# A change to a kernel

A Trainium2 kernel in raw Bass. Each change is traced through the code before it is run; then its result is given, and at the end why.

## The inputs

From the reference program:

~~~python
D_MODEL = 1024
BATCH = 1
SEQ = 256
DEPTH = 1
N_NSA_HEADS = 8
N_KV_HEADS = 2
GQA_GROUP = N_NSA_HEADS // N_KV_HEADS
HEAD_DIM = 64
NSA_WIDTH = N_NSA_HEADS * HEAD_DIM
KV_WIDTH = N_KV_HEADS * HEAD_DIM
N_BRANCHES = 3
N_GATES = N_BRANCHES * N_NSA_HEADS
CMP_BLOCK = 32
CMP_STRIDE = 16
CMP_HIDDEN = 4 * HEAD_DIM
SLC_BLOCK = 64
SLC_TOPK = 16
N_LOCAL_BLOCKS = 2
WINDOW = 512
Q_BLOCK = 128
GMLP_WIDTH = D_MODEL - NSA_WIDTH
N_GMLP_GROUPS = 8
GMLP_GROUP_DIM = GMLP_WIDTH // N_GMLP_GROUPS
GMLP_CHUNK = 128
IN_WIDTH = NSA_WIDTH + 6 * KV_WIDTH + N_GATES + 2 * GMLP_WIDTH
D_FF = ((8 * D_MODEL + 3 * 256 - 1) // (3 * 256)) * 256
N_BUCKETS = 32
REL_MAX_DISTANCE = 128
RMS_EPS = 1e-6
LN_EPS = 1e-5
gather_blocks = jax.vmap(jax.vmap(lambda blocks, ix: blocks[ix]))
CHUNK = 64
EPS = 1e-6
ATTN_HEADS = 16
Q_RANK = 256
KV_RANK = 128
IDX_HEADS = 16
IDX_DIM = 64
TOPK_MAX = 256
NUM_BUCKETS = 32
MAX_DISTANCE = 128
D_INNER = 2 * D_MODEL
SSD_HEADDIM = 64
SSD_GROUPS = 8
def setup_inputs(seed=0):
    out = dict(first_inputs(seed))
    for name, value in second_inputs(seed + 1).items():
        if name != "x":
            out[name + "_2"] = value
    return out
def setup_inputs(seed=0):
    import zlib
    import numpy as np
    out = dict(_drawn_inputs(seed))
    spreads = {}
    factors = {'cmp_pos_k': 8.0,
     'gmlp_ln_b': 6.46,
     'ada_b_2': 2.821,
     'pre_norm_mix_2': 3.737,
     'post_norm_mix_2': 6.491,
     'pre_norm_ffn_2': 4.632,
     'post_norm_ffn_2': 6.746,
     'q_norm_2': 8.0,
     'kv_norm_2': 8.0,
     'rel_bias_2': 7.071,
     'kidx_norm_2': 8.0,
     'conv_b_2': 8.0,
     'd_skip_2': 200.0,
     'ssd_norm_2': 6.615}
    for name, (base, spread) in spreads.items():
        noise = np.random.default_rng([zlib.crc32(name.encode()), seed]).standard_normal(out[name].shape)
        drawn = base * np.exp(spread * noise) if base else spread * noise
        out[name] = jnp.asarray(drawn.astype(out[name].dtype))
    for name, factor in factors.items():
        out[name] = (out[name] * factor).astype(out[name].dtype)
    return out
~~~

## The kernel

This version passes the check below. Parts that the changes do not touch are left out, as marked.

~~~python
from contextlib import ExitStack
import numpy as np
import concourse.bass as bass
from concourse import mybir
F32 = mybir.dt.float32
F32R = mybir.dt.float32r
BF16 = mybir.dt.bfloat16
I32 = mybir.dt.int32
ALU = mybir.AluOpType
ACT = mybir.ActivationFunctionType
AX = mybir.AxisListType
P = 128
S = 256
# ... lines 14 to 19 stand in the diff
KV1 = G1 * DH
NCMP, CSTRIDE, CBLOCK = 15, 16, 32
NCP = 16
# ... lines 23 to 34 left out
DI = 2048
KI = DI // P
# ... lines 37 to 39 left out
RING = 4
UNIT = 1024
AHEAD = 2
def shape_constants():
    r = np.arange(P)
    ident = np.eye(P, dtype=np.float32)
# ... lines 46 to 53 left out
    lo[16], hi[16] = 2.0e9, -2.0e9
    cols = np.zeros((P, 4), np.float32)
# ... lines 56 to 61 stand in the diff
        hot[max(b for b in range(32) if T5_FIRST[b] <= S - 1 - c), c] = 1.0
    return np.ascontiguousarray(mats, np.float32), hot
def at(i, per, const):
    return const if i is None else i * per + const
# ... lines 66 to 69 left out
def _emit(nc, ctx, a, out):
    def sem(name):
        return ctx.enter_context(nc.semaphore(name))
    def sb(name, shape, dt=F32, where=ctx):
        return where.enter_context(nc.sbuf_tensor(name, shape, dt))
    bank = [ctx.enter_context(nc.psum_tensor(f"bank{i}", [P, 512], F32)) for i in range(8)]
    bank3 = [b[:, :].rearrange("p (a n) -> p a n", a=2) for b in bank]
    w_raw = sb("w_raw", [P, RING, UNIT])
    w_hi = sb("w_hi", [P, RING, UNIT], F32R)
    w_lo = sb("w_lo", [P, RING, UNIT], F32R)
    h_hi = sb("h_hi", [P, KD, S], F32R)
    h_lo = sb("h_lo", [P, KD, S], F32R)
    ff_hi = sb("ff_hi", [P, KF, S], F32R)
    ff_lo = sb("ff_lo", [P, KF, S], F32R)
    xT = sb("xT", [P, KD, S])
    work = sb("work", [P, KD, S])
    mT = sb("mT", [P, KD, S])
# ... lines 87 to 97 stand in the diff
    p1 = ExitStack()
    x_tok = sb("x_tok", [P, TT, D], F32, p1)
    table1 = sb("table1", [32, H1], F32, p1)
    toep = sb("toep", [P, H1, TOEP], F32, p1)
    w_gates = sb("w_gates", [P, KD, 24], F32, p1)
# ... lines 103 to 122 left out
    hot = zu[:, :, :].rearrange("p t s -> p (t s)")[0:32, 0:2 * S]
    bias_row = wsT[:, :, :].rearrange("p g t -> p (g t)")[0:H1, 0:2 * S]
# ... lines 125 to 127 left out
    mix = x_tok[:, :, :].rearrange("p t d -> p (t d)").rearrange("p (k s) -> p k s", k=KD)
# ... lines 129 to 139 left out
    szT = sb("szT", [P, KI, S], F32, p2)
# ... lines 141 to 155 left out
    mT_flat = mT[:, :, :].rearrange("p k s -> p (k s)")
# ... lines 157 to 186 left out
    xsT = sb("xsT", [P, KI, S], F32, pb)
    x_dt = sb("x_dt", [P, TT, DI], F32, pb)
    bT = sb("bT", [P, NG, S], F32, pb)
    cT = sb("cT", [P, NG, S], F32, pb)
    cbm = var_sd[:, :, :].rearrange("p a s -> p (a s)")[:, 0:384]
    pb.close()
    p2.close()
    ud = work_flat[:, 0:512].rearrange("p (b t s) -> p b t s", b=2, t=2)
# ... lines 195 to 201 stand in the diff
            self.n, self.ks, self.reader = n, ks, reader
            self.u0, self.b0 = Stream.units, Stream.blocks
            self.act0, self.dve0 = Stream.act_blocks, Stream.dve_blocks
# ... lines 205 to 208 left out
    s_kc = Stream(1, (4, 4), "dve")
    s_in = Stream(8, (4, 4), "act")
    s_cmp = Stream(2, (4, 4, 4, 4), "act")
    s_wo = Stream(4, (4, 4), "act")
    s_gu = Stream(22, (4, 4), "pair")
    s_dn = Stream(4, (4, 4, 4, 4, 4, 2), "act")
# ... lines 215 to 222 left out
    s_os = Stream(4, (4, 4, 4, 4), "dve")
    s_wo2 = Stream(4, (4, 4), "act")
    s_gu2 = Stream(22, (4, 4), "pair")
    s_dn2 = Stream(4, (4, 4, 4, 4, 4, 2), "act")
# ... lines 227 to 229 left out
    act_read, dve_read = sem("act_read"), sem("dve_read")
    act_own, dve_own, pool_own = sem("act_own"), sem("dve_own"), sem("pool_own")
    consts_in, rows_in, x_in, hot_in = sem("consts_in"), sem("rows_in"), sem("x_in"), sem("hot_in")
# ... lines 233 to 237 left out
                                             sem("ssd_in"), sem("uv_in"))
    out_done = sem("out_done")
# ... lines 240 to 247 stand in the diff
    tblk_hi_ready, tblk_lo_ready = sem("tblk_hi_ready"), sem("tblk_lo_ready")
    hid_ready, kcvc_mm, kcvc_ready = sem("hid_ready"), sem("kcvc_mm"), sem("kcvc_ready")
# ... lines 250 to 269 left out
    xs_T, xs_ready, cb_mm, cb_ready, ud_ready, seg_mm, dec_ready, m_mat, y_mm, y_ready = (
        sem("xs_T"), sem("xs_ready"), sem("cb_mm"), sem("cb_ready"), sem("ud_ready"),
        sem("seg_mm"), sem("dec_ready"), sem("m_mat"), sem("y_mm"), sem("y_ready"))
    y_gain, y_hi, y_lo, mix2_ready = sem("y_gain"), sem("y_hi"), sem("y_lo"), sem("mix2_ready")
    out_T, out_act, out_ready = sem("out_T"), sem("out_act"), sem("out_ready")
    C_MIX, C_MIXP, C_FFN, C_FFNP, C_MIX2, C_MIXP2, C_FFN2, C_FFNP2, C_C = (8 * i for i in range(9))
# ... lines 276 to 281 stand in the diff
        def v(name):
            x = a[name]
            return (x if len(x.shape) == 1 else x.rearrange("a n -> (a n)")).rearrange(
                "(t p) -> t p", p=P)
        for c, name in ((C_MIX, "norm_mix_pre"), (C_MIXP, "norm_mix_post"), (C_FFN, "norm_ffn_pre"),
                        (C_FFNP, "norm_ffn_post"), (C_MIX2, "pre_norm_mix_2"),
                        (C_MIXP2, "post_norm_mix_2"), (C_FFN2, "pre_norm_ffn_2"),
                        (C_FFNP2, "post_norm_ffn_2"), (C_C, "c_2"), (C_SSD, "ssd_norm_2"),
                        (C_CONVB, "conv_b_2"), (C_QN, "q_norm_2")):
            x = v(name)
            yield rows[c:c + x.shape[0], 0, :], x
        ki = a["kidx_norm_2"].rearrange("(a n) -> a n", a=1)
        yield rows[C_KI:C_KI + 1, 0, 0:64], ki
        yield rows[C_KI:C_KI + 1, 0, 64:128], ki
        yield rows[:, 1, :], a["conv_w_2"].rearrange("w (t p) -> (w t) p", p=P)
        yield rows[0:48, 2, :], v("ada_b_2")
        yield rows[POS_K:POS_K + 16, 2, :], a["cmp_pos_k"][0].rearrange("(t a) d -> t (a d)", a=2)
        yield rows[POS_V:POS_V + 16, 2, :], a["cmp_pos_v"][0].rearrange("(t a) d -> t (a d)", a=2)
    n_rows_dma = 18
    w_in, w_in2 = a["w_in"][0], a["w_in_2"]
    TILES1 = [(h, qt) for hp in range(H1 // 2) for qt in range(TT) for h in (2 * hp, 2 * hp + 1)]
# ... lines 303 to 309 stand in the diff
                sp.wait_ge(hi_ready, at(i, per, u - RING + 1))
                sp.wait_ge(lo_ready, at(i, per, u - RING + 1))
            sp.dma_start(dst, src.rearrange("(k p) c -> p k c", p=P)).then_inc(landed[u % RING], 16)
        def load_block(st, b, w, c0, i=None, per=0, ci=0, ncol=256):
# ... lines 314 to 351 left out
        load_stream(s_gb, w_in2, 7664)
        load_stream(s_os, a["w_o_ssd_2"], 0)
# ... lines 354 to 372 stand in the diff
                       ).then_inc(gates_in, 16)
        for n, name in enumerate(("cmp_w2_k", "cmp_w2_v")):
# ... lines 375 to 381 left out
        for t, name in ((ln_g, "gmlp_ln_g"), (ln_b, "gmlp_ln_b")):
            pool.dma_start(t[:, :], bass.AP(a[name].tensor, 0, [[0, P], [1, GW]])).then_inc(ln_in, 16)
        pool.wait_ge(bias_ready, 1)
        pool.dma_start(bias_dram, bias_row[:, :]).then_inc(bias_out, 16)
        pool.wait_ge(bias_out, 16)
        pool.wait_ge(x_T, 2)
# ... lines 388 to 394 stand in the diff
                if c or i is not None:
                    pool.wait_ge(ada_used, at(i, per, 8 * c + 2 * j - 6))
                pool.dma_start(ada_raw[:, j, :].rearrange("p (k c) -> p k c", k=2),
                               ada[:, 2 * j:2 * j + 2, bass.ds(at(i, 512, 512 * c), 512)]
                               ).then_inc(ada_in[j], 16)
# ... lines 400 to 406 stand in the diff
        pool.dma_start(pos_i[:, S:S + TT], a["positions_2"][0].rearrange("(t p) -> p t", p=P),
                       allow_slow_non_contiguous=True).then_inc(pos_in, 16)
# ... lines 409 to 411 left out
        pool.dma_start(dt_bias[:, :], bass.AP(a["dt_bias_2"].tensor, 0, [[0, P], [1, HS]])).then_inc(ssd_in, 16)
        pool.dma_start(a_row[:, :], bass.AP(a["a_log_2"].tensor, 0, [[0, P], [1, HS]])).then_inc(ssd_in, 16)
# ... lines 414 to 421 left out
        pool.affine_select(out=pick[:, :], in_=pick[:, :], pattern=[[1, 16 * P]], compare_op=ALU.is_ge,
                           fill=0.0, base=0, channel_multiplier=-16).then_inc(pool_own, 1)
        pool.wait_ge(pool_own, 2)
        pool.affine_select(out=pick[:, :], in_=pick[:, :], pattern=[[-1, 16 * P]], compare_op=ALU.is_ge,
                           fill=0.0, base=15, channel_multiplier=16).then_inc(pick_ready, 1)
# ... lines 427 to 434 left out
    def _(act):
        own, done_units = [0], [0]
        def link(ins):
            own[0] += 1
            ins.then_inc(act_own, 1)
            act.wait_ge(act_own, own[0])
        def split(i, per, u, n=UNIT):
            act.wait_ge(landed[u % RING], at(i, 4 * per, 16 * (u // RING + 1)))
            if u >= RING:
                act.wait_ge(unit_used, at(i, per, u - RING + 1))
            act.activation(w_hi[:, u % RING, 0:n], w_raw[:, u % RING, 0:n], ACT.Copy).then_inc(hi_ready, 1)
# ... lines 446 to 449 left out
        def before_block(st, b):
            end = st.u0 + (b + 1) * len(st.ks)
            split_to(end + AHEAD)
            act.wait_ge(unit_used, end)
        def loop_block(st, b, i, blocks_per_turn=2):
            n = len(st.ks)
            for j in range(n):
                split(i, n * blocks_per_turn, st.u0 + b * n + AHEAD + j)
# ... lines 458 to 481 stand in the diff
                act.wait_ge(dve_read, at(i, 1, st.dve0))
                act.activation(silu_g[:, :, :], bank3[st.b0 % 2], ACT.Silu).then_inc(act_read, 1)
                for j in range(2):
                    split(i, 4, st.u0 + 4 + j)
                act.wait_ge(dve_read, at(i, 1, st.dve0 + 1))
# ... lines 487 to 501 stand in the diff
            src = bank3[(s_in.b0 + b) % 2]
            for g in range(G1):
                for half in range(2):
                    act.activation(kdup[64 * half:64 * half + 64, g, br, :],
                                   src[64 * g:64 * g + 64, 0, :], ACT.Copy)
            act.activation(v_tok[:, :, br * KV1:(br + 1) * KV1],
                           src[:, 1, :].rearrange("p (t d) -> p t d", t=TT), ACT.Copy
                           ).then_inc(act_read, 1)
        read_kv(0, 0)
        for b in (1, 2):
            before_block(s_in, b)
            act.activation(qT[:, 2 * b - 2:2 * b, :], bank3[(s_in.b0 + b) % 2], ACT.Copy,
                           scale=DH ** -0.5).then_inc(act_read, 1)
        read_kv(3, 1)
        for b in (4, 5):
            before_block(s_in, b)
            act.activation(gv[:, :, 256 * (b - 4):256 * (b - 3)], bank3[(s_in.b0 + b) % 2],
                           ACT.Gelu_apprx_tanh).then_inc(act_read, 1)
        for b in (6, 7):
            before_block(s_in, b)
            act.activation(zu[:, 2 * (b - 6):2 * (b - 5), :], bank3[(s_in.b0 + b) % 2],
                           ACT.Gelu_apprx_tanh).then_inc(act_read, 1)
# ... lines 524 to 533 left out
        act.activation(ln_st[:, :, 2:3], ln_st[:, :, 1:2], ACT.Sqrt).then_inc(ln_sd, 1)
        act.wait_ge(kcvc_mm, 1)
        act.activation(kc_dup[:, :], bank[6][:, 0:2 * NCMP], ACT.Copy)
        act.activation(vc[:, :, :], bank[6][0:NCMP, 128:256].rearrange("p (g d) -> p g d", g=2),
                       ACT.Copy).then_inc(kcvc_ready, 1)
        for n in range(len(TILES1) + 1):
            if n < len(TILES1):
                nk = P * (TILES1[n][1] + 1)
                act.wait_ge(max_ready, n + 1)
                for br, (c0, cn) in enumerate(((0, NCMP), (NCP, nk), (NCP + S, nk))):
                    ins = act.activation(probs[:, n % 2, c0:c0 + cn], probs[:, n % 2, c0:c0 + cn], ACT.Exp,
                                         bias=st1[:, n % 2, 0, br:br + 1],
                                         accum_out=st1[:, n % 2, 1, br:br + 1])
                ins.then_inc(exp_ready, 1)
            if n >= 1:
                m = n - 1
                half, qt = TILES1[m][0] % 2, TILES1[m][1]
# ... lines 551 to 553 left out
                act.activation(pT[0:NCMP, m % 2, 0, :], bank[4 + half][0:NCMP, P:2 * P], ACT.Copy)
                act.activation(pT[:, m % 2, 1:3 + 2 * qt, :],
# ... lines 556 to 576 stand in the diff
                if b == 0:
                    act.activation(junk[:, t, :], bank3[s_lat.b0 % 2][:, t, :], ACT.Square,
                                   accum_out=st2[:, t, 0:1])
                else:
                    act.activation(junk[:, 2 + t, 0:CKV], bank3[(s_lat.b0 + 1) % 2][:, t, 0:CKV], ACT.Square,
# ... lines 582 to 586 left out
        act.activation(st2[:, :, 6:9], st2[:, :, 3:6], ACT.Sqrt).then_inc(lat_sd, 1)
        act.wait_ge(qn_ready, 1)
        act.activation(ff_hi[:, 0:2, :], rn[:, :, :], ACT.Copy).then_inc(qn_hi, 1)
        for b in range(s_uq.n):
            before_block(s_uq, b)
            act.activation(uq[:, :, 2 * b:2 * b + 2].rearrange("p q h -> p h q"),
                           bank3[(s_uq.b0 + b) % 2], ACT.Copy, scale=CKV ** -0.5).then_inc(act_read, 1)
        for b in range(s_qi.n):
            before_block(s_qi, b)
            act.activation(qi[:, 2 * b:2 * b + 2, :], bank3[(s_qi.b0 + b) % 2], ACT.Copy
                           ).then_inc(act_read, 1)
# ... lines 598 to 611 left out
        for n in range(NTILE + 1):
            if n < NTILE:
                act.wait_ge(lt_max, n + 1)
                act.activation(p2buf[:, n % 2, :], bank[2 + n % 2][:, 0:S], ACT.Exp,
                               bias=st3[:, n % 2, 0:1], accum_out=st3[:, n % 2, 1:2]).then_inc(lt_exp, 1)
            if n >= 1:
# ... lines 618 to 621 left out
                act.activation(p2T[:, m % 2, :, :],
                               bank[4 + m % 2][:, 0:S].rearrange("p (k r) -> p k r", k=2),
                               ACT.Copy).then_inc(lt_pT, 1)
        for b in range(4):
            act.wait_ge(uv_mm, b + 1)
            act.activation(ff_hi[:, 8 + 2 * b:10 + 2 * b, :], bank3[2 + b], ACT.Copy).then_inc(uv_hi, 1)
        with act.Fori(0, s_ga.n // 2) as i:
            for b in range(2):
                loop_block(s_ga, b, i)
                act.activation(mT[:, bass.ds(at(i, 4, 2 * b), 2), :], bank3[(s_ga.b0 + b) % 2],
                               ACT.Sigmoid).then_inc(act_read, 1)
# ... lines 633 to 637 left out
        link(act.activation(dt_sc[:, 1, :, :], dt_sc[:, 1, :, :], ACT.Ln, bias=1.0))
        act.activation(a_row[:, :], a_row[:, :], ACT.Exp).then_inc(dt_b, 1)
        for b in range(s_xbc.n):
            split_to(s_xbc.u0 + (b + 1) * 2 + AHEAD)
            act.wait_ge(dve_read, s_xbc.dve0 + b + 1)
# ... lines 643 to 656 stand in the diff
            for b in range(2):
                loop_block(s_gb, b, i)
                act.activation(work[:, bass.ds(at(i, 4, 2 * b), 2), :], bank3[(s_gb.b0 + b) % 2],
                               ACT.Sigmoid).then_inc(act_read, 1)
# ... lines 661 to 684 stand in the diff
        def link(ins):
            own[0] += 1
            ins.then_inc(dve_own, 1)
            dve.wait_ge(dve_own, own[0])
        def lo_of(dst, src, hi):
            return dve.tensor_tensor(dst, src, hi.bitcast(F32), ALU.subtract)
        def split(i, per, u):
            r = u % RING
            dve.wait_ge(hi_ready, at(i, per, u + 1))
            lo_of(w_lo[:, r, :], w_raw[:, r, :], w_hi[:, r, :]).then_inc(lo_ready, 1)
# ... lines 695 to 698 left out
        def before_block(st, b):
            end = st.u0 + (b + 1) * len(st.ks)
            split_to(end + AHEAD)
            dve.wait_ge(unit_used, end)
        def end_loop(st):
            done_units[0] = st.u0 + st.n * len(st.ks) + AHEAD
        def follow(st):
            n = 2 * len(st.ks)
            with dve.Fori(0, st.n // 2) as i:
# ... lines 708 to 737 stand in the diff
                    split(i, 4, st.u0 + 2 + j)
# ... lines 739 to 742 left out
                dve.wait_ge(unit_used, at(i, 4, st.u0 + 4))
                dve.wait_ge(act_read, at(i, 1, st.act0 + 1))
                dve.tensor_tensor(ffv[:, :, :], silu_g[:, :, :], bank3[(st.b0 + 1) % 2], ALU.mult
                                  ).then_inc(dve_read, 1)
                dve.wait_ge(ff_hi_ready, at(i, 1, ff0 + 1))
# ... lines 748 to 768 stand in the diff
                tok = bank3[s_kc.b0 % 2][64 * g:64 * g + 64, n, :].rearrange("p (j t a) -> p t j a", t=8, a=2)
                for par in range(2):
                    rows64 = slice(64 * par, 64 * par + 64)
# ... lines 772 to 780 left out
        lo_of(tblk_lo[:, :, :, :], tblk[:, :, :, :], tblk_hi[:, :, :, :]).then_inc(tblk_lo_ready, 1)
# ... lines 782 to 784 left out
        dve.wait_ge(act_read, s_in.act0 + 6)
# ... lines 786 to 821 left out
        for n in range(len(TILES1) + 3):
# ... lines 823 to 849 left out
            if n >= 6 and (n - 6) % 4 == 0:
# ... lines 851 to 863 stand in the diff
                src = ada_raw[:, k // 2, (k % 2) * 512:(k % 2 + 1) * 512]
                if k % 2 == 0:
                    dve.wait_ge(ada_in[k // 2], at(i, 16, 16 * (c + 1)))
                if k == 0:
                    ins = dve.tensor_scalar(acc, src, c_silu[:, 0:1], None, ALU.mult)
                else:
                    dve.wait_ge(ada_used, at(i, 8, 8 * c + k))
# ... lines 871 to 874 left out
        multiply_pairs(s_gu, 0, extra=lambda i: modulate(i, 8, 1))
        dve.wait_ge(ada_mm, 1)
        link(dve.tensor_tensor(mod[:, :], bank[6][:, 0:48], cols[:, 2, ADA_B:ADA_B + 48], ALU.add))
        for n, (m0, c0, plus) in enumerate(((8, C_MIX2, 1.0), (16, C_MIXP2, 0.0), (32, C_FFN2, 1.0),
                                            (40, C_FFNP2, 0.0))):
            ins = dve.scalar_tensor_tensor(gains[:, n, :], mod[:, m0:m0 + 8], plus, cols[:, 0, c0:c0 + 8],
# ... lines 881 to 891 stand in the diff
        link(dve.tensor_copy(last_f[:, :], last_i[:, :]))
        link(dve.tensor_scalar(last_f[:, :], last_f[:, :], 64.0, None, ALU.add))
# ... lines 894 to 913 left out
        for n, count in enumerate((QR, CKV, 64)):
# ... lines 915 to 1011 left out
        for b in range(s_xbc.n):
            before_block(s_xbc, b)
            src = bank3[(s_xbc.b0 + b) % 2]
            dst = (xsT[:, 2 * b:2 * b + 2, :] if b < 8 else bT[:, 2 * b - 16:2 * b - 14, :] if b < 12
# ... lines 1016 to 1040 left out
        for h in range(HS + 2):
# ... lines 1042 to 1053 left out
            if h >= 3 and h % 2 == 1:
                i = (h - 3) // 2
                dve.wait_ge(y_mm, 2 * i + 2)
# ... lines 1057 to 1067 stand in the diff
        for b in range(s_os.n):
            before_block(s_os, b)
            if b == 0:
                dve.wait_ge(act_read, s_gb.act0 + s_gb.n)
            part = work[:, 2 * b:2 * b + 2, :]
            dve.tensor_tensor(part, bank3[(s_os.b0 + b) % 2], part, ALU.mult).then_inc(dve_read, 1)
            dve.wait_ge(dve_read, s_os.dve0 + b + 1)
# ... lines 1075 to 1094 stand in the diff
            b = st.b0 + n
            if i is None and n >= 2 or i is not None:
                for s, e0 in ((act_read, st.act0), (dve_read, st.dve0)):
                    if (st.reader == "act") == (s is act_read) and st.reader != "pair":
                        pe.wait_ge(s, at(i, 2, e0 + n - 1))
                if st.reader == "pair":
                    if n % 2 == 0:
                        pe.wait_ge(act_read, at(i, 1, st.act0 + n // 2))
                    else:
                        pe.wait_ge(dve_read, at(i, 1, st.dve0 + n // 2))
        def enter(st):
            if st.act0:
# ... lines 1107 to 1113 stand in the diff
            for nk in st.ks:
                pe.wait_ge(lo_ready, at(i, per, u + 1))
                hi = w_hi[:, u % RING, 0:nk * 256].rearrange("p (k c) -> p k c", k=nk)
# ... lines 1117 to 1122 stand in the diff
                            ins = pe.matmul(out_b[:, s, :], w[:, kk, c], x[:, k, :], start=first,
                                            stop=end and last and s == 1, skip_group_check=True)
                            first = False
                    k += 1
                ins.then_inc(unit_used, 1)
                u += 1
        def tm_block(st, n, x_hi, x_lo, ncol=256):
# ... lines 1130 to 1147 left out
        def kv_block(st, n):
# ... lines 1149 to 1151 left out
            for j in range(2):
# ... lines 1153 to 1156 left out
                for kk in range(4):
# ... lines 1158 to 1162 left out
                    for t in range(TT):
                        c = slice(t * P, t * P + P)
                        for w, x, last in ((hi, h_hi, False), (hi, h_lo, False), (lo, h_hi, True)):
# ... lines 1166 to 1201 stand in the diff
        fm_block(s_in, 2, h_hi, h_lo)
        kv_block(s_in, 3)
        tm_block(s_in, 4, h_hi, h_lo)
        tm_block(s_in, 5, h_hi, h_lo)
# ... lines 1206 to 1245 left out
        for half in range(2):
# ... lines 1247 to 1266 left out
        for n in range(len(TILES1) + 2):
            if n < len(TILES1):
                h, qt = TILES1[n]
                half, g, nk = h % 2, h // 4, P * (qt + 1)
# ... lines 1271 to 1279 left out
            if 1 <= n <= len(TILES1):
# ... lines 1281 to 1286 left out
                for br in range(2):
                    for kt in range(qt + 1):
                        c0 = (br * (qt + 1) + kt) * P
                        k0 = NCP + br * S + kt * P
                        ins = pe.transpose(bank[6][:, c0:c0 + P], probs[:, m % 2, k0:k0 + P], ident)
                ins.then_inc(pT_mm, 1)
            if n >= 2:
                m = n - 2
                h, qt = TILES1[m]
                half, g, hp = h % 2, h // 4, m // 4
# ... lines 1297 to 1301 left out
                for br in range(2):
                    for kt in range(qt + 1):
                        ins = pe.matmul(o, v_tok[:, kt, br * KV1 + 64 * g:br * KV1 + 64 * g + 64],
# ... lines 1305 to 1316 stand in the diff
                            start=True, stop=True)
        ins.then_inc(ada_mm, 1)
        pe.wait_ge(ff_lo_ready, 11)
# ... lines 1320 to 1326 stand in the diff
        pe.wait_ge(ssd_in, 80)
        for t in range(TT):
            for k in range(KD):
                ins = pe.matmul(bank[6][:, HS * t:HS * t + HS], work[:, k, t * P:(t + 1) * P],
# ... lines 1331 to 1349 left out
        for r in range(8):
# ... lines 1351 to 1353 left out
            for j in range(4):
                half, h = j // 2, 4 * r4 + 2 * (j % 2) + j // 2
# ... lines 1356 to 1396 left out
        for h in range(H2):
            half = h % 2
# ... lines 1399 to 1405 left out
        fm_stream(s_oa, ff_hi, ff_lo, k0=8)
# ... lines 1407 to 1419 left out
        for h in range(HS + 1):
# ... lines 1421 to 1438 left out
            if h >= 1:
                m = h - 1
                i, half = m // 2, m % 2
                pe.wait_ge(m_mat, m + 1)
                if half == 0 and i >= 2:
                    pe.wait_ge(y_ready, i - 1)
                r64 = slice(64 * half, 64 * half + 64)
                pe.matmul(bank[4 + i % 2][r64, 0:S], x_dt[:, 0, 64 * m:64 * m + 64], m_buf[:, m % 2, 0:S],
# ... lines 1447 to 1473 stand in the diff
    nc = bacc.Bacc("TRN2", target_bir_lowering=False, num_devices=1)
    mats, hot = shape_constants()
    arrays = {name: np.ascontiguousarray(x) for name, x in inputs.items()}
    arrays["shape_mats"], arrays["shape_hot"] = mats, hot
# ... lines 1478 to 1483 left out
~~~

## The check

Each version is built for the chip and then run in the instruction-level simulator with its race detector on. The run must end, and the outputs must be finite and agree with the reference within bounds. A version can fail by a data race, a semaphore race, a deadlock, NaN or inf, wrong values, a read of memory that it has not written, or a refusal by the build. The simulator fills memory that was never written with NaN and refuses most reads of bytes that still belong to an earlier tile.

## Change 1, to the kernel above

~~~diff
--- before.py
+++ after.py
@@ -14,6 +14,9 @@
 TT = S // P
 D = 1024
 KD = D // P
+CT = 2
+NCH = KD // CT
+RMS_EPS = 1.0e-6
 NEG = -1.0e30
 NEG_TAKEN = -3.0e38
 H1, G1, DH = 8, 2, 64
@@ -56,6 +59,7 @@
     cols[:, 0] = np.tile(lo, 4)
     cols[:, 1] = np.tile(hi, 4)
     cols[:, 2] = r >= CBLOCK - 1
+    cols[:, 3] = RMS_EPS
     mats = np.concatenate([ident, upper, tri, ones, tri, ident[::-1], cols], axis=1)
     hot = np.zeros((32, 2 * S), np.float32)
     for c in range(S):
@@ -87,11 +91,12 @@
     mats = sb("mats", [P, 6 * P + 4])
     ident, upper, tri, ones = (mats[:, i * P:(i + 1) * P] for i in range(4))
     tri_ones, tri_ones_tri, flip = mats[:, 2 * P:4 * P], mats[:, 2 * P:5 * P], mats[:, 5 * P:6 * P]
-    range_lo, range_hi, has_block = (mats[:, 6 * P + i:6 * P + i + 1] for i in range(3))
+    range_lo, range_hi, has_block, eps = (mats[:, 6 * P + i:6 * P + i + 1] for i in range(4))
     cols = sb("cols", [P, 3, P])
     rstd = sb("rstd", [P, S])
     var_sd = sb("var_sd", [P, 2, S])
-    var, sd = var_sd[:, 0, :], var_sd[:, 1, :]
+    sd = var_sd[:, 1, :]
+    warm = sb("warm", [P, 16])
     mod = sb("mod", [P, 48])
     gains = sb("gains", [P, 4, KD])
     c_silu = sb("c_silu", [P, KD])
@@ -195,7 +200,6 @@
     decay = work_flat[:, 512:1280].rearrange("p (b n) -> p b n", b=2)
     m_buf = work_flat[:, 1280:2048].rearrange("p (b n) -> p b n", b=2)
     out_tok = mT_flat.rearrange("p (t d) -> p t d", t=TT)
-    ysq = x_dt[:, :, :].rearrange("p t d -> p (t d)").rearrange("p (k s) -> p k s", k=KI)
     class Stream:
         units, blocks, act_blocks, dve_blocks = 0, 0, 0, 0
         def __init__(self, n, ks, reader):
@@ -240,8 +244,7 @@
     rows_T, cols_ready, x_T, x_act, x_dve = (sem("rows_T"), sem("cols_ready"), sem("x_T"),
                                              sem("x_act"), sem("x_dve"))
     bias_mm, bias_ready = sem("bias_mm"), sem("bias_ready")
-    sq_ready, ss_ready, var_ready, sd_ready = (sem("sq_ready"), sem("ss_ready"), sem("var_ready"),
-                                               sem("sd_ready"))
+    sq_ready, ss_ready, sd_ready = sem("sq_ready"), sem("ss_ready"), sem("sd_ready")
     h_ready, h_hi_ready, h_lo_ready = sem("h_ready"), sem("h_hi_ready"), sem("h_lo_ready")
     x_ready = sem("x_ready")
     gate_mm, gates_act, gates_ready = sem("gate_mm"), sem("gates_act"), sem("gates_ready")
@@ -276,6 +279,9 @@
     C_SSD, C_CONVB, C_QN, C_KI = 72, 88, 120, 122
     R_USED = (123, 128, 80)
     ADA_B, POS_K, POS_V = 0, 48, 64
+    SQ0 = (None, 0, 4, 8, 12, 16, 20, 28, 32, 36)
+    def chunk(c):
+        return slice(CT * c, CT * c + CT)
     def col(tile, c):
         return cols[:, tile, c:c + 1]
     def fill_rows():
@@ -303,7 +309,10 @@
     block = ctx.enter_context(nc.Block())
     @block.sync
     def _(sp):
-        sp.dma_start(x_tok[:, :, :], a["x"][0].rearrange("(t p) d -> p t d", p=P)).then_inc(x_in, 16)
+        for t in range(TT):
+            sp.dma_start(x_tok[:, t, :], a["x"][0, t * P:(t + 1) * P, :]).then_inc(x_in, 16)
+        for dst, src in list(fill_rows())[::2]:
+            sp.dma_start(dst, src).then_inc(rows_in, 16)
         def load(i, per, u, src, nk, ncol, part=None):
             dst = w_raw[:, u % RING, 0:nk * ncol].rearrange("p (k c) -> p k c", k=nk)
             if u >= RING:
@@ -354,19 +363,14 @@
         load_stream(s_wo2, a["w_out_2"], 0)
         load_pairs(s_gu2, a["w_ffn_in_2"], FF)
         load_stream(s_dn2, a["w_ffn_out_2"], 0)
-        for t in range(TT):
-            sp.wait_ge(out_act, t + 1)
-            sp.wait_ge(out_ready, t + 1)
-            sp.dma_start(out[0, t * P:(t + 1) * P, :], out_tok[:, t, :]).then_inc(out_done, 16)
-        sp.wait_ge(out_done, 16 * TT)
+        for half, ready in ((0, out_act), (1, out_ready)):
+            for t in range(TT):
+                sp.wait_ge(ready, t + 1)
+                c = slice(512 * half, 512 * half + 512)
+                sp.dma_start(out[0, t * P:(t + 1) * P, c], out_tok[:, t, c]).then_inc(out_done, 16)
+        sp.wait_ge(out_done, 2 * 16 * TT)
     @block.gpsimd
     def _(pool):
-        pool.dma_start(mats[:, :], a["shape_mats"]).then_inc(consts_in, 16)
-        n = 0
-        for dst, src in fill_rows():
-            pool.dma_start(dst, src).then_inc(rows_in, 16)
-            n += 1
-        assert n == n_rows_dma
         pool.dma_start(hot[:, :], a["shape_hot"]).then_inc(hot_in, 16)
         pool.dma_start(table1[:, :], a["rel_bias"]).then_inc(hot_in, 16)
         pool.dma_start(w_gates[:, :, :], w_in[:, 1280:1304].rearrange("(k p) c -> p k c", p=P)
@@ -388,7 +392,7 @@
         for h0, h1, dst in ((0, 5, hankel_a), (5, H1, hankel_b)):
             pool.dma_start(dst, bass.AP(bias_dram.tensor, h0 * 2 * S, [[1, P], [2 * S, h1 - h0], [1, TOEP]])
                            ).then_inc(toep_in, 16)
-        pool.wait_ge(x_ready, 1)
+        pool.wait_ge(x_ready, NCH)
         ada = a["ada_w_2"].rearrange("(k p) c -> p k c", p=P)
         def load_ada(i, per, c):
             for j in range(4):
@@ -400,7 +404,7 @@
         load_ada(None, 0, 0)
         with pool.Fori(0, 11) as i:
             load_ada(i, 8, 1)
-        pool.wait_ge(x_ready, 2)
+        pool.wait_ge(x_ready, 2 * NCH)
         pool.wait_ge(mod_ready, 1)
         pool.dma_start(kv_gain[:, :], bass.AP(a["kv_norm_2"].tensor, 0, [[0, P], [1, CKV]])).then_inc(lat_in, 16)
         pool.dma_start(pos_i[:, 0:S], bass.AP(a["positions_2"].tensor, 0, [[0, P], [1, S]])).then_inc(pos_in, 16)
@@ -458,24 +462,23 @@
             act.wait_ge(unit_used, at(i, n * blocks_per_turn, st.u0 + (b + 1) * n))
         def end_loop(st):
             done_units[0] = st.u0 + st.n * len(st.ks) + AHEAD
-        def square(n, ready, value, src):
-            act.wait_ge(ready, value)
-            act.activation(work[:, :, :], src, ACT.Square).then_inc(sq_ready, 1)
-        def root(n):
-            act.wait_ge(var_ready, n)
-            act.activation(sd, var, ACT.Sqrt).then_inc(sd_ready, 1)
-        def operand_hi(n):
-            act.wait_ge(h_ready, n)
-            act.activation(h_hi[:, :, :], work[:, :, :], ACT.Copy).then_inc(h_hi_ready, 1)
+        def square_x(m):
+            for c in range(NCH):
+                act.wait_ge(x_ready, NCH * (m - 1) + c + 1)
+                act.activation(work[:, chunk(c), :], xT[:, chunk(c), :], ACT.Square).then_inc(sq_ready, 1)
+        def root(n, count=D):
+            act.activation(warm[:, n:n + 1], eps, ACT.Sqrt)
+            act.wait_ge(ss_ready, n)
+            act.activation(sd, bank[7][:, 0:S], ACT.Sqrt, bias=eps, scale=1.0 / count).then_inc(sd_ready, 1)
+        def operand_hi(n, src, ready, base):
+            for c in range(NCH):
+                act.wait_ge(ready, base + c + 1)
+                act.activation(h_hi[:, chunk(c), :], src[:, chunk(c), :], ACT.Copy).then_inc(h_hi_ready, 1)
         def read_m(st):
-            with act.Fori(0, st.n // 2) as i:
-                for b in range(2):
-                    loop_block(st, b, i)
-                    ins = act.activation(mT[:, bass.ds(at(i, 4, 2 * b), 2), :],
-                                         bank3[(st.b0 + b) % 2], ACT.Copy)
-                    ins.then_inc(act_read, 1)
-            end_loop(st)
-            act.wait_ge(act_read, st.act0 + st.n)
+            for b in range(st.n):
+                before_block(st, b)
+                act.activation(work[:, chunk(b), :], bank3[(st.b0 + b) % 2], ACT.Square).then_inc(sq_ready, 1)
+                act.activation(mT[:, chunk(b), :], bank3[(st.b0 + b) % 2], ACT.Copy).then_inc(act_read, 1)
         def read_pairs(st):
             with act.Fori(0, st.n // 2) as i:
                 loop_block(st, 0, i)
@@ -487,15 +490,19 @@
                 act.activation(ff_hi[:, bass.ds(at(i, 2, 0), 2), :], ffv[:, :, :], ACT.Copy
                                ).then_inc(ff_hi_ready, 1)
             end_loop(st)
-        act.wait_ge(x_T, 1)
+        act.dma_start(mats[:, :], a["shape_mats"]).then_inc(consts_in, 16)
+        for dst, src in list(fill_rows())[1::2]:
+            act.dma_start(dst, src).then_inc(rows_in, 16)
         for j in (0, 1):
-            ins = act.activation(xT[:, 2 * j:2 * j + 2, :], bank3[2 + j], ACT.Copy)
-        ins.then_inc(x_act, 1)
-        act.wait_ge(x_act, 1)
-        square(1, x_dve, 1, xT[:, :, :])
+            act.wait_ge(x_T, j + 1)
+            act.activation(xT[:, chunk(j), :], bank3[2 + j], ACT.Copy)
+            act.activation(work[:, chunk(j), :], bank3[2 + j], ACT.Square).then_inc(sq_ready, 1)
+        for j in (2, 3):
+            act.wait_ge(x_dve, j - 1)
+            act.activation(work[:, chunk(j), :], xT[:, chunk(j), :], ACT.Square).then_inc(sq_ready, 1)
+        root(1)
         split_to(AHEAD)
-        root(1)
-        operand_hi(1)
+        operand_hi(1, work, h_ready, 0)
         split_to(s_kc.u0 + 2 + AHEAD)
         def read_kv(b, br):
             before_block(s_in, b)
@@ -556,21 +563,20 @@
                                bank[6][:, 0:2 * (qt + 1) * P].rearrange("p (k q) -> p k q", q=P),
                                ACT.Copy).then_inc(pT_ready, 1)
         act.wait_ge(att_ready, H1 // 2)
-        act.activation(h_hi[:, :, :], mix[:, :, :], ACT.Copy).then_inc(h_hi_ready, 1)
+        for c in range(NCH):
+            act.activation(h_hi[:, chunk(c), :], mix[:, chunk(c), :], ACT.Copy).then_inc(h_hi_ready, 1)
         read_m(s_wo)
-        square(2, act_read, s_wo.act0 + s_wo.n, mT[:, :, :])
         root(2)
-        square(3, x_ready, 1, xT[:, :, :])
+        square_x(1)
         root(3)
         act.activation(c_silu[:, :], cols[:, 0, C_C:C_C + KD], ACT.Silu).then_inc(c_ready, 1)
-        operand_hi(2)
+        operand_hi(3, work, h_ready, NCH)
         read_pairs(s_gu)
         read_m(s_dn)
-        square(4, act_read, s_dn.act0 + s_dn.n, mT[:, :, :])
         root(4)
-        square(5, x_ready, 2, xT[:, :, :])
+        square_x(2)
         root(5)
-        operand_hi(3)
+        operand_hi(4, work, h_ready, 2 * NCH)
         for b in range(2):
             before_block(s_lat, b)
             for t in range(TT):
@@ -643,14 +649,21 @@
             dst = (xsT[:, 2 * b:2 * b + 2, :] if b < 8 else bT[:, 2 * b - 16:2 * b - 14, :] if b < 12
                    else cT[:, 2 * b - 24:2 * b - 22, :])
             act.activation(dst, dst, ACT.Silu).then_inc(xbc_ready, 1)
+        def square_y(i):
+            act.wait_ge(y_ready, i + 1)
+            ins = act.activation(xsT[:, i, :], szT[:, i, :], ACT.Square)
+            if i % CT == CT - 1:
+                ins.then_inc(sq_ready, 1)
         for h in range(HS):
             act.wait_ge(seg_mm, h + 1)
             if h >= 2:
                 act.wait_ge(m_mat, h - 1)
             act.activation(decay[:, h % 2, :], bank[2 + h % 2][:, 0:384], ACT.Exp).then_inc(dec_ready, 1)
-        act.wait_ge(y_ready, KI)
-        act.activation(ysq, szT[:, :, :], ACT.Square).then_inc(sq_ready, 1)
-        root(6)
+            if h >= 4 and h % 2 == 0:
+                square_y((h - 4) // 2)
+        square_y(KI - 2)
+        square_y(KI - 1)
+        root(6, DI)
         act.wait_ge(y_gain, 1)
         act.activation(ff_hi[:, 0:KI, :], szT[:, :, :], ACT.Copy).then_inc(y_hi, 1)
         with act.Fori(0, s_gb.n // 2) as i:
@@ -661,24 +674,18 @@
         end_loop(s_gb)
         for b in range(s_os.n):
             split_to(s_os.u0 + (b + 1) * 4 + AHEAD)
-        act.wait_ge(mix2_ready, s_os.n)
-        act.activation(h_hi[:, :, :], mT[:, :, :], ACT.Copy).then_inc(h_hi_ready, 1)
+        operand_hi(5, mT, mix2_ready, 0)
         read_m(s_wo2)
-        square(7, act_read, s_wo2.act0 + s_wo2.n, mT[:, :, :])
         root(7)
-        square(8, x_ready, 3, xT[:, :, :])
+        square_x(3)
         root(8)
-        operand_hi(4)
+        operand_hi(6, work, h_ready, 3 * NCH)
         read_pairs(s_gu2)
-        for b in range(s_dn2.n):
-            before_block(s_dn2, b)
-            act.activation(mT[:, 2 * b:2 * b + 2, :], bank3[(s_dn2.b0 + b) % 2], ACT.Copy
-                           ).then_inc(act_read, 1)
-        square(9, act_read, s_dn2.act0 + s_dn2.n, mT[:, :, :])
+        read_m(s_dn2)
         root(9)
-        for j in range(2):
-            act.wait_ge(out_T, 2 * j + 1)
-            act.activation(out_tok[:, j, 0:512], bank[2 + 2 * j][:, :], ACT.Copy).then_inc(out_act, 1)
+        act.wait_ge(out_T, 1)
+        for t in range(TT):
+            act.activation(out_tok[:, t, 0:512], bank[2 + 2 * t][:, :], ACT.Copy).then_inc(out_act, 1)
     @block.vector
     def _(dve):
         own, done_units = [0], [0]
@@ -708,30 +715,33 @@
                 for j in range(n):
                     split(i, n, st.u0 + AHEAD + j)
             end_loop(st)
-        def variance(n, count=D):
-            dve.wait_ge(ss_ready, n)
-            dve.tensor_scalar(var, bank[7][:, 0:S], 1.0 / count, 1e-6, ALU.mult, ALU.add
-                              ).then_inc(var_ready, 1)
+        def rstd_of(n):
             dve.wait_ge(sd_ready, n)
             link(dve.reciprocal(rstd[:, :], sd))
-        def pre_norm(gain, shift=None):
-            for k in range(KD):
-                ins = dve.scalar_tensor_tensor(work[:, k, :], xT[:, k, :], gain(k), rstd[:, :],
+        def normed(c, src, gain):
+            for k in range(CT * c, CT * c + CT):
+                ins = dve.scalar_tensor_tensor(work[:, k, :], src[:, k, :], gain(k), rstd[:, :],
                                                ALU.mult, ALU.mult)
-            if shift is not None:
-                link(ins)
-                for k in range(KD):
-                    ins = dve.tensor_scalar(work[:, k, :], work[:, k, :], shift(k), None, ALU.add)
-            ins.then_inc(h_ready, 1)
-        def operand_lo(n, src):
-            dve.wait_ge(h_hi_ready, n)
-            lo_of(h_lo[:, :, :], src, h_hi[:, :, :]).then_inc(h_lo_ready, 1)
+            return ins
+        def operand_lo(c, n, src):
+            dve.wait_ge(h_hi_ready, NCH * (n - 1) + c + 1)
+            lo_of(h_lo[:, chunk(c), :], src[:, chunk(c), :], h_hi[:, chunk(c), :]).then_inc(h_lo_ready, 1)
+        def pre_norm(n, gain, shift=None):
+            for c in range(NCH + 1):
+                if c < NCH:
+                    ins = normed(c, xT, gain)
+                    if shift is not None:
+                        link(ins)
+                        for k in range(CT * c, CT * c + CT):
+                            ins = dve.tensor_scalar(work[:, k, :], work[:, k, :], shift(k), None, ALU.add)
+                    ins.then_inc(h_ready, 1)
+                if c >= 1:
+                    operand_lo(c - 1, n, work)
         def post_norm(gain):
-            for k in range(KD):
-                ins = dve.scalar_tensor_tensor(work[:, k, :], mT[:, k, :], gain(k), rstd[:, :],
-                                               ALU.mult, ALU.mult)
-            link(ins)
-            dve.tensor_tensor(xT[:, :, :], xT[:, :, :], work[:, :, :], ALU.add).then_inc(x_ready, 1)
+            for c in range(NCH):
+                link(normed(c, mT, gain))
+                dve.tensor_tensor(xT[:, chunk(c), :], xT[:, chunk(c), :], work[:, chunk(c), :], ALU.add
+                                  ).then_inc(x_ready, 1)
         def multiply_pairs(st, ff0, extra=None):
             with dve.Fori(0, st.n // 2) as i:
                 for j in range(2):
@@ -748,21 +758,19 @@
                 lo_of(ff_lo[:, bass.ds(at(i, 2, 0), 2), :], ffv[:, :, :],
                       ff_hi[:, bass.ds(at(i, 2, 0), 2), :]).then_inc(ff_lo_ready, 1)
             end_loop(st)
+        for j in (2, 3):
+            dve.wait_ge(x_T, j + 1)
+            dve.tensor_copy(xT[:, chunk(j), :], bank3[2 + j]).then_inc(x_dve, 1)
         dve.wait_ge(bias_mm, 1)
-        dve.tensor_copy(bias_row[:, 0:S], bank[7][0:H1, 0:S])
+        dve.tensor_copy(bias_row[:, 0:S], bank[1][0:H1, 0:S])
         dve.memset(bias_row[:, S:2 * S], NEG).then_inc(bias_ready, 1)
         dve.wait_ge(rows_T, 1)
         for t in range(3):
             ins = dve.tensor_copy(cols[:, t, 0:R_USED[t]], bank[6][:, t * P:t * P + R_USED[t]])
         link(ins)
-        dve.wait_ge(x_T, 2)
-        for j in (2, 3):
-            ins = dve.tensor_copy(xT[:, 2 * j:2 * j + 2, :], bank3[2 + j])
-        ins.then_inc(x_dve, 1)
         split_to(AHEAD)
-        variance(1)
-        pre_norm(lambda k: col(0, C_MIX + k))
-        operand_lo(1, work[:, :, :])
+        rstd_of(1)
+        pre_norm(1, lambda k: col(0, C_MIX + k))
         before_block(s_kc, 0)
         for n, pos in ((0, POS_K), (1, POS_V)):
             for g in range(G1):
@@ -851,13 +859,13 @@
                 hp = (n - 6) // 4
                 dve.wait_ge(pv_mm, 4 * hp + 4)
                 dve.tensor_copy(mix[:, hp, :], bank3[7][:, hp % 2, :]).then_inc(att_ready, 1)
-        operand_lo(2, mix[:, :, :])
+        for c in range(NCH):
+            operand_lo(c, 2, mix)
         follow(s_wo)
-        variance(2)
+        rstd_of(2)
         post_norm(lambda k: col(0, C_MIXP + k))
-        variance(3)
-        pre_norm(lambda k: col(0, C_FFN + k))
-        operand_lo(3, work[:, :, :])
+        rstd_of(3)
+        pre_norm(3, lambda k: col(0, C_FFN + k))
         def modulate(i, per, c):
             acc = ada_acc[:, bass.ds(at(i, 512, 512 * c), 512)]
             for k in range(KD):
@@ -881,11 +889,10 @@
                                            ALU.add, ALU.mult)
         ins.then_inc(mod_ready, 1)
         follow(s_dn)
-        variance(4)
+        rstd_of(4)
         post_norm(lambda k: col(0, C_FFNP + k))
-        variance(5)
-        pre_norm(lambda k: gains[:, 0, k:k + 1], lambda k: mod[:, k:k + 1])
-        operand_lo(4, work[:, :, :])
+        rstd_of(5)
+        pre_norm(4, lambda k: gains[:, 0, k:k + 1], lambda k: mod[:, k:k + 1])
         dve.wait_ge(pos_in, 32)
         dve.tensor_copy(pos_f[:, :], pos_i[:, :])
         link(dve.tensor_scalar(last_i[:, :], pos_i[:, S:S + TT], -64, None, ALU.bitwise_and))
@@ -1057,11 +1064,11 @@
                 link(dve.scalar_tensor_tensor(xsT[:, i, :], xsT[:, i, :], skip[:, i:i + 1],
                                               bank[4 + i % 2][:, 0:S], ALU.mult, ALU.add))
                 dve.tensor_tensor(szT[:, i, :], szT[:, i, :], xsT[:, i, :], ALU.mult).then_inc(y_ready, 1)
-        dve.wait_ge(sq_ready, 6)
+        dve.wait_ge(sq_ready, SQ0[6] + KI // CT)
         for k in range(KI):
             ins = dve.tensor_scalar(szT[:, k, :], szT[:, k, :], col(0, C_SSD + k), None, ALU.mult)
         ins.then_inc(y_gain, 1)
-        variance(6, DI)
+        rstd_of(6)
         dve.wait_ge(y_hi, 1)
         lo_of(ff_lo[:, 0:KI, :], szT[:, :, :], ff_hi[:, 0:KI, :]).then_inc(y_lo, 1)
         follow(s_gb)
@@ -1075,20 +1082,20 @@
             link(dve.tensor_tensor(part, part, rstd[:, :].unsqueeze(1).broadcast_to([P, 2, S]), ALU.mult))
             dve.tensor_tensor(mT[:, 2 * b:2 * b + 2, :], mT[:, 2 * b:2 * b + 2, :], part, ALU.add
                               ).then_inc(mix2_ready, 1)
-        operand_lo(5, mT[:, :, :])
+        for c in range(NCH):
+            operand_lo(c, 5, mT)
         follow(s_wo2)
-        variance(7)
+        rstd_of(7)
         post_norm(lambda k: gains[:, 1, k:k + 1])
-        variance(8)
-        pre_norm(lambda k: gains[:, 2, k:k + 1], lambda k: mod[:, 24 + k:25 + k])
-        operand_lo(6, work[:, :, :])
+        rstd_of(8)
+        pre_norm(6, lambda k: gains[:, 2, k:k + 1], lambda k: mod[:, 24 + k:25 + k])
         multiply_pairs(s_gu2, 11)
         split_to(n_units)
-        variance(9)
+        rstd_of(9)
         post_norm(lambda k: gains[:, 3, k:k + 1])
-        for j in range(2):
-            dve.wait_ge(out_T, 2 * j + 2)
-            dve.tensor_copy(out_tok[:, j, 512:1024], bank[3 + 2 * j][:, :]).then_inc(out_ready, 1)
+        dve.wait_ge(out_T, 2)
+        for t in range(TT):
+            dve.tensor_copy(out_tok[:, t, 512:1024], bank[3 + 2 * t][:, :]).then_inc(out_ready, 1)
     @block.tensor
     def _(pe):
         def free_bank(st, n, i=None):
@@ -1107,7 +1114,7 @@
                 pe.wait_ge(act_read, st.act0)
             if st.dve0:
                 pe.wait_ge(dve_read, st.dve0)
-        def fm_block(st, n, x_hi, x_lo, i=None, turn=2, k0=0):
+        def fm_block(st, n, x_hi, x_lo, i=None, turn=2, k0=0, lo0=None):
             free_bank(st, n, i)
             out_b = bank3[(st.b0 + n) % 2]
             u, k, first, per = st.u0 + n * len(st.ks), k0, True, turn * len(st.ks)
@@ -1117,6 +1124,8 @@
                 lo = w_lo[:, u % RING, 0:nk * 256].rearrange("p (k c) -> p k c", k=nk)
                 for kk in range(nk):
                     end = kk == nk - 1 and u == st.u0 + (n + 1) * len(st.ks) - 1
+                    if lo0 is not None and k % CT == 0:
+                        pe.wait_ge(h_lo_ready, lo0 + k // CT + 1)
                     for s in range(2):
                         c = slice(s * P, s * P + P)
                         for w, x, last in ((hi, x_hi, False), (hi, x_lo, False), (lo, x_hi, True)):
@@ -1166,36 +1175,38 @@
                             ins = pe.matmul(out_b[:, 1, c], x[:, k, c], w[:, kk, P:2 * P], start=False,
                                             stop=k == KD - 1 and t == 1 and last, skip_group_check=True)
                 ins.then_inc(unit_used, 1)
-        def fm_stream(st, x_hi, x_lo, k0=0):
+        def fm_stream(st, x_hi, x_lo, k0=0, lo0=None):
             enter(st)
-            with pe.Fori(0, st.n // 2) as i:
+            if lo0 is not None:
+                fm_block(st, 0, x_hi, x_lo, lo0=lo0)
+                fm_block(st, 1, x_hi, x_lo)
+            with pe.Fori(0 if lo0 is None else 1, st.n // 2) as i:
                 for n in range(2):
                     fm_block(st, n, x_hi, x_lo, i, 2, k0)
         def sum_squares(n, sq, tiles=KD):
-            pe.wait_ge(sq_ready, n)
             for k in range(tiles):
+                if k % CT == 0:
+                    pe.wait_ge(sq_ready, SQ0[n] + k // CT + 1)
                 ins = pe.matmul(bank[7][:, 0:S], ones, sq[:, k, :], start=k == 0, stop=k == tiles - 1)
             ins.then_inc(ss_ready, 1)
         pe.wait_ge(consts_in, 16)
-        pe.wait_ge(hot_in, 32)
-        pe.matmul(bank[7][0:H1, :], table1[:, :], hot[:, :], start=True, stop=True).then_inc(bias_mm, 1)
+        pe.wait_ge(x_in, 16 * TT)
+        for j in range(4):
+            for k in (0, 1):
+                for t in range(TT):
+                    ins = pe.transpose(bank[2 + j][:, k * S + t * P:k * S + (t + 1) * P],
+                                       x_tok[:, t, (2 * j + k) * P:(2 * j + k + 1) * P], ident)
+            ins.then_inc(x_T, 1)
         pe.wait_ge(rows_in, 16 * n_rows_dma)
         for t in range(3):
             ins = pe.transpose(bank[6][:, t * P:t * P + R_USED[t]], rows[0:R_USED[t], t, :],
                                ident[0:R_USED[t], 0:R_USED[t]])
         ins.then_inc(rows_T, 1)
-        pe.wait_ge(x_in, 16)
-        for j in range(4):
-            for k in (0, 1):
-                for t in range(TT):
-                    ins = pe.transpose(bank[2 + j][:, k * S + t * P:k * S + (t + 1) * P],
-                                       x_tok[:, t, (2 * j + k) * P:(2 * j + k + 1) * P], ident)
-            if j % 2:
-                ins.then_inc(x_T, 1)
+        sum_squares(1, work)
+        pe.wait_ge(hot_in, 32)
+        pe.matmul(bank[1][0:H1, :], table1[:, :], hot[:, :], start=True, stop=True).then_inc(bias_mm, 1)
+        fm_block(s_kc, 0, h_hi, h_lo, lo0=0)
         pe.wait_ge(bias_ready, 1)
-        sum_squares(1, work)
-        pe.wait_ge(h_lo_ready, 1)
-        fm_block(s_kc, 0, h_hi, h_lo)
         kv_block(s_in, 0)
         pe.wait_ge(dve_read, 1)
         fm_block(s_in, 1, h_hi, h_lo)
@@ -1305,12 +1316,10 @@
                                         pT[:, m % 2, 1 + br * (qt + 1) + kt, :], start=False,
                                         stop=br == 1 and kt == qt)
                 ins.then_inc(pv_mm, 1)
-        pe.wait_ge(h_lo_ready, 2)
-        fm_stream(s_wo, h_hi, h_lo)
+        fm_stream(s_wo, h_hi, h_lo, lo0=NCH)
         sum_squares(2, work)
         sum_squares(3, work)
-        pe.wait_ge(h_lo_ready, 3)
-        fm_stream(s_gu, h_hi, h_lo)
+        fm_stream(s_gu, h_hi, h_lo, lo0=2 * NCH)
         pe.wait_ge(ada_used, 8 * 12)
         for c in range(48):
             ins = pe.matmul(bank[6][:, c:c + 1], ada_acc[:, c * P:(c + 1) * P], ones[:, 0:1],
@@ -1320,7 +1329,7 @@
         fm_stream(s_dn, ff_hi, ff_lo)
         sum_squares(4, work)
         sum_squares(5, work)
-        pe.wait_ge(h_lo_ready, 4)
+        pe.wait_ge(h_lo_ready, 4 * NCH)
         enter(s_lat)
         tm_block(s_lat, 0, h_hi, h_lo)
         tm_block(s_lat, 1, h_hi, h_lo, ncol=208)
@@ -1447,27 +1456,26 @@
                           start=True, stop=False)
                 pe.matmul(bank[4 + i % 2][r64, P:S], x_dt[:, 1, 64 * m:64 * m + 64],
                           m_buf[:, m % 2, S:S + P], start=False, stop=True).then_inc(y_mm, 1)
-        sum_squares(6, ysq, KI)
+        sum_squares(6, xsT, KI)
         fm_stream(s_gb, h_hi, h_lo)
         pe.wait_ge(y_lo, 1)
         enter(s_os)
         fm_stream(s_os, ff_hi, ff_lo)
-        pe.wait_ge(h_lo_ready, 5)
-        fm_stream(s_wo2, h_hi, h_lo)
+        fm_stream(s_wo2, h_hi, h_lo, lo0=4 * NCH)
         sum_squares(7, work)
         sum_squares(8, work)
-        pe.wait_ge(h_lo_ready, 6)
-        fm_stream(s_gu2, h_hi, h_lo)
+        fm_stream(s_gu2, h_hi, h_lo, lo0=5 * NCH)
         pe.wait_ge(ff_lo_ready, 22)
         fm_stream(s_dn2, ff_hi, ff_lo)
         sum_squares(9, work)
-        pe.wait_ge(x_ready, 4)
-        for t in range(TT):
-            for k in range(KD):
+        for k in range(KD):
+            if k % CT == 0:
+                pe.wait_ge(x_ready, 3 * NCH + k // CT + 1)
+            for t in range(TT):
                 ins = pe.transpose(bank[2 + 2 * t + k // 4][:, (k % 4) * P:(k % 4 + 1) * P],
                                    xT[:, k, t * P:(t + 1) * P], ident)
-                if k % 4 == 3:
-                    ins.then_inc(out_T, 1)
+            if k % 4 == 3:
+                ins.then_inc(out_T, 1)
 def kernel(**inputs):
     import concourse.bacc as bacc
     from concourse.bass_utils import run_bass_kernel_spmd
~~~

### Trace

1. Hunks in order.
   - Constants: `CT=2`, `NCH=4`, column `6 * P + 3` of `mats` becomes `eps`; `var` is dropped and `warm` [P,16] added.
   - `ysq` goes; `var_ready` goes; `SQ0` and `chunk` come.
   - Sync: `x_in` by two DMAs, even rows on SP; the output goes as four DMAs. Pool loses the `mats` and rows DMAs and waits `x_ready` for 4 and 8.
   - ACT: chunked squares, `root` reading bank 7 directly, `read_m` unrolled with squares into `work`, `square_y` into `xsT`, `mats` and odd rows DMAs.
   - DVE: chunked `pre_norm`, `post_norm`, `operand_lo`; the bias is read from bank 1.
   - PE: `lo0` waits, chunked `sum_squares`, a new opening order, final transposes with k outer.

2. Counts of `sq_ready`. Norm 1 gives 4, `read_m(s_wo)` 8, `square_x(1)` 12, `read_m(s_dn)` 16, `square_x(2)` 20, `square_y` eight more for 28, then 32, 36, 40. `SQ0` is 0,4,8,12,16,20,28,32,36 for n=1..9, so each matches its group. The DVE wait `SQ0[6] + KI // CT` is 28.

3. Counts of the others. `h_ready` goes 4,8,12,16, against bases 0, NCH, 2NCH, 3NCH. `h_hi_ready` goes 4..24 over six operands, and `operand_lo` waits `NCH*(n-1)+c+1` for n=1..6. `h_lo_ready` bases for PE are 0,4,8, then the wait for 16, then 16 and 20. `x_ready` goes 4,8,12,16. Rows: 12 names plus 2 `ki`, 1 conv, 1 ada, 2 pos make 18 DMAs, nine per queue, total 288 as waited.

4. Opening. PE waits `consts_in`, `x_in` 32, transposes into banks 2..5 with one `x_T` each. ACT takes banks 2,3 on 1,2; DVE takes 4,5 on 3,4. The `warm` read of `eps` follows `x_T`, which follows PE's `consts_in` wait. Circular wait? `bias_mm` comes after `sum_squares(1)`, which needs ACT's four squares, which need from DVE only `x_dve`, incremented before DVE waits `bias_mm`. It makes progress.

5. Pool keeps `pool.wait_ge(x_T, 2)`, which used to mean all transposes and now means half. The hankel DMAs may target `x_tok`; the alias lines are left out. They sit behind `bias_ready`, which DVE gives only after waiting `x_T` 3 and 4 and `bias_mm`. All transposes are therefore complete anyway.

6. Bias in bank 1: `s_kc` uses bank 0 and `kv_block(s_in, 0)` uses bank 1, behind `pe.wait_ge(bias_ready, 1)`. Ordered. Whether `rows` overlaps `work` cannot be seen; no claim is made.

7. `read_m` writes `work` and `mT` during the stream. For `s_wo2`, could ACT overwrite `mT` chunk 0 while DVE `operand_lo(c, 5, mT)` reads? ACT waits `unit_used` for block 0, whose matmuls wait all four `h_lo_ready` steps (k=0,2,4,6). All lo operands exist first. For `s_dn`, PE has waited `ff_lo_ready` 11 before block 0.

8. `root` and bank 7. Could `sum_squares(3)` overwrite bank 7 while `root(2)` reads? Its first wait, `sq_ready` 9, needs `x_ready` 1, which follows DVE's `sd_ready` 2 wait. `post_norm` writes `work` only after `sd_ready`, hence after `ss_ready`. `square_x` rewrites chunk c only after the add that read it.

9. `fm_stream` with `lo0`: blocks 0 and 1 static, then `Fori(1, n//2)`. At i=1, n=0 the bank wait is `2+e0-1` = e0+1, i.e. block 0 has been read; in pair form it is `act0+1`. Unit waits use per=4, ring slots stay aligned. ACT's `split_to(end+AHEAD)` at `s_dn` block 0 needs `unit_used` u0+4, which PE reaches without ACT's later reads.

10. `square_y`. At h=4 ACT waits `y_ready` 1, given by DVE at its h=3; at h=30 it takes i=13; then 14 and 15 after the loop. The needed `y_mm` 2i+2 = h-2 concerns heads up to h-3, whose decays ACT has already issued. DVE's read of `xsT[:, i, :]` precedes `y_ready`. DVE's gain write to `szT` waits 28. Lines 1042 to 1053 are left out; no printed line makes a cycle.

11. The end. PE: for k=0 it waits `x_ready` 13, for k=2 it waits 14, and after k=3 both t transposes are done and `out_T` becomes 1. Banks 2 and 4 are complete, so the PSUM side is right. For k=4 it waits 15, for k=6 it waits 16, then `out_T` is 2, with banks 3 and 5 complete.

12. Where do the copies land? `out_tok = mT_flat.rearrange("p (t d) -> p t d", t=TT)`, with d=1024. ACT after `out_T` 1 writes `out_tok[:, 0, 0:512]`, floats 0..511, which is `mT` k=0,1 (chunk 0). It then writes `out_tok[:, 1, 0:512]`, floats 1024..1535, which is `mT` k=4,5 (chunk 2).

13. Who still reads chunk 2 of `mT`? DVE's last `post_norm` does `link(normed(c, mT, gain))` for c=2, reading `mT[:, 4, :]` and `mT[:, 5, :]`, and only afterwards raises `x_ready` to 15. `out_T` 1 depends on `x_ready` 14 at most, meaning c=1 is finished. ACT has no other wait after `root(9)`. Before the change, `pe.wait_ge(x_ready, 4)` stood ahead of every transpose and covered all reads of `mT`. Now nothing orders ACT's write of floats 1024..1535 with DVE's read of them. The Trainium skill's overview says engines are independent and order only through semaphores.

14. The neighbours: DVE's own `out_tok` copies follow its `mT` reads on its queue and wait `out_T` 2, which needs `x_ready` 16. The t=0 ACT write touches chunk 0, already past. Only the t=1 ACT copy is exposed. In time DVE probably finishes c=2 first, so values would probably be right, but the missing order is there on every run.

15. Weighing: counters, rings and banks close; the one open pair is ACT's `out_tok[:, 1, 0:512]` write against DVE's `normed(2, mT)` read. A race detector working from semaphore order should report this as a data race in SBUF. The forecast is a data race at the tail of the kernel.

Verdict before the run: it fails with a data race (chance of passing: 7 in 100).

### Result

The version failed with a data race.

~~~text
RaceCondition: Single-core race (core 0)
WRITE(mT) without proper synchronization with prior op READ(mT) which is DVE instruction #1366, but this WRITE is only synchronized with DVE instructions through #1365.
Prior Instruction I-4820 : DVE TensorScalarPtr out=[dt.float32@work_set+1024:[[2048, 128], [1, 256]]] in=[dt.float32@mT_set+1024:[[2048, 128], [1, 256]], dt.float32@gains_set+28:[[32, 128], [1, 1]], dt.float32@rstd_set:[[256, 128], [1, 256]]] op0=AluOpType.mult reverse0=False op1=AluOpType.mult reverse1=False apply_transpose=False is_tensor_scalar_addr=False is_scalar_tensor_tensor=True is_tensor_tensor_scan=False negate_second_output=False 
Current Instruction I-2571 : ACT Activation out=[dt.float32@mT_set+1024:[[2048, 128], [1, 512]]] in=[dt.float32@bank4_set:[[512, 128], [1, 512]], 0, 1, 0] func=ActivationFunctionType.Copy  update:S[out_act]++1
~~~

## Trying a fix

Step 13 found this. The write `mT_set+1024`, 512 wide from `bank4`, is ACT's t=1 copy; the read #1366, with `gains_set+28`, is k=4 of the last `post_norm`. ACT must wait for `x_ready` 15, the first count raised after both chunk 2 reads.

~~~diff
--- before.py
+++ after.py
@@ -686,4 +686,5 @@
         act.wait_ge(out_T, 1)
         for t in range(TT):
+            act.wait_ge(x_ready, 3 * NCH + 2 * t + 1)
             act.activation(out_tok[:, t, 0:512], bank[2 + 2 * t][:, :], ACT.Copy).then_inc(out_act, 1)
     @block.vector
~~~

The waits are 13 and 15. Count 15 comes from the chunk 2 add, which waits through `link` for the reads of k=4 and k=5. DVE raises it without needing either ACT copy, so no cycle forms, and count 16 is ordered after count 15. DVE's own copies follow its reads and `out_T` 2. The remaining risk is a later fault in the output DMAs or in the values, which looks small. Chance of passing: 93 in 100.

The patched version passed the check.

The run confirms the cause: one wait before ACT's t=1 copy ends the race, though the patched version was not run on a chip. The patch cures the fault. Its wait for 13 at t=0 adds nothing, since `out_T` 1 already rests on `x_ready` 14. It gives up only the overlap of the t=1 copy with DVE's chunk 2. Waiting for `out_T` 2 before that copy would also serve, with more order.

## Why change 1 failed

A wait for one tensor can also stand for the end of the reads of another, and so protect every view of that other: `x_ready` counts the adds into `xT`, but each add also follows reads of `mT`, which `out_tok` views. Before the change `pe.wait_ge(x_ready, 4)` stood ahead of all transposes, so `out_T` implied that every `mT` read was over.

On a chip the order is missing too. The Trainium skill's architecture overview calls unsynchronised access by independent engines a real hazard. A late DVE read would corrupt `xT` chunk 2; not run, and timing probably hides it.

The trace in hindsight. The forecast was right, and by the true cause. Steps 12 and 13 decided it, and they hold: floats 1024 to 1535 are k=4 and 5, and `out_T` 1 rests on `x_ready` 14 (12 from three earlier norms plus 2). The recounted totals hold: `sq_ready` 40, `x_ready` 16, 18 row DMAs, and `square_y` i=13 at h=30. Step 10 left the DVE lines between the heads unseen, step 5 left the hankel placement and step 6 left the `rows` placement. The patched version keeps all the changed lines and adds one line of waits, so those doubts are settled for the check. Step 14's guess that values would probably be right stays untested.

To carry over. When one whole-tensor wait is split into per-chunk waits, list every buffer that the old wait also protected, aliases included, and check that each early write's byte range lies inside chunks whose reads the remaining waits cover, or give the write a wait of its own: here a token-major view of `mT` crossed its feature-major chunks.
